# A change to a kernel

A Trainium2 kernel in Tile for eight cores. Each change is traced through the code before it is run; then its result is given, and at the end why.

## The inputs

From the reference program:

~~~python
D_MODEL = 1024
BATCH = 1
SEQ = 256
DEPTH = 2
PLE_DIM = 256
FOX_HEADS = 8
FOX_HEAD_DIM = 64
FOX_WIDTH = FOX_HEADS * FOX_HEAD_DIM
Q_BLOCK = 128
POOL_WINDOWS = (2, 4, 8, 16)
POOL_GROUPS = 4
POOL_GROUP_DIM = 128
POOL_WIDTH = POOL_GROUPS * POOL_GROUP_DIM
GDN_HEADS = 4
GDN_HEAD_DIM = 128
GDN_WIDTH = GDN_HEADS * GDN_HEAD_DIM
GDN_CONV = 4
GDN_CHUNK = 64
N_BRANCHES = 3
IN_SPLITS = (3 * FOX_WIDTH, FOX_HEADS, POOL_WIDTH, 3 * GDN_WIDTH, GDN_HEADS, GDN_HEADS, GDN_WIDTH, N_BRANCHES * D_MODEL)
IN_WIDTH = sum(IN_SPLITS)
PEER_HEADS = 8
PEER_KEYS = 128
PEER_N_EXPERTS = PEER_KEYS * PEER_KEYS
PEER_QUERY_DIM = 256
PEER_HALF = PEER_QUERY_DIM // 2
PEER_TOPK = 16
PEER_TOKEN_BLOCK = 128
DEEPNORM_ALPHA = (2 * DEPTH) ** 0.25
DEEPNORM_BETA = (8 * DEPTH) ** -0.25
LN_EPS = 1e-5
RMS_EPS = 1e-6
L2_EPS = 1e-6
kernel_name = "hybrid_fox_pool_gdn_peer_deepnorm"
~~~

The reference program's inputs, by name, type and shape, before any split over the cores:

~~~text
x: bfloat16 [1, 256, 1024]
p: bfloat16 [2, 1, 256, 256]
w_in: bfloat16 [2, 1024, 7184]
fox_fb: bfloat16 [2, 8]
pool_w: bfloat16 [2, 4, 128, 128]
pool_scale: bfloat16 [2, 512]
gdn_conv: bfloat16 [2, 4, 1, 1536]
gdn_a_log: bfloat16 [2, 4]
gdn_dt_bias: bfloat16 [2, 4]
gdn_norm: bfloat16 [2, 128]
w_branch: bfloat16 [2, 3, 512, 1024]
w_out: bfloat16 [2, 1024, 1024]
ln1_g: bfloat16 [2, 1024]
ln1_b: bfloat16 [2, 1024]
peer_wq: bfloat16 [2, 1024, 2048]
peer_k1: bfloat16 [2, 8, 128, 128]
peer_k2: bfloat16 [2, 8, 128, 128]
peer_u: bfloat16 [2, 16384, 1024]
peer_v: bfloat16 [2, 16384, 1024]
ple_gate: bfloat16 [2, 1024, 1024]
ple_proj: bfloat16 [2, 256, 1024]
ln2_g: bfloat16 [2, 1024]
ln2_b: bfloat16 [2, 1024]
~~~

## The kernel

This version passes the check below. Parts that the changes do not touch are left out, as marked.

~~~python
from contextlib import ExitStack
import ml_dtypes
import numpy as np
import concourse.bass as bass
from concourse import mybir
BF = mybir.dt.bfloat16
F32 = mybir.dt.float32
U32 = mybir.dt.uint32
A = mybir.AluOpType
AF = mybir.ActivationFunctionType
AXX = mybir.AxisListType.X
ALL = ("core_a", "core_b", "hbm")
PAIR = ("core_a", "core_b")
GROUPS = [list(range(8))]
NL = 2
ALPHA = 4 ** 0.25
NEG = -1e30
def input_shard_spec():
    return {
        "fox_fb": (None, ALL),
        "pool_w": (None, PAIR, None, "hbm"),
        "pool_scale": (None, ALL),
# ... lines 23 to 48 left out
    for lev in range(7):
# ... lines 50 to 57 left out
        src, dst = t[:, None], t[None, :]
# ... lines 59 to 66 left out
def kernel(tc, ins, outs):
    nc = tc.nc
    V, S, G, T, SP = nc.vector, nc.scalar, nc.gpsimd, nc.tensor, nc.sync
# ... lines 70 to 74 left out
    with ExitStack() as es:
# ... lines 76 to 85 left out
        def sb(shape, dt, name, pool=None, **k):
            return (pool or ap_).tile(shape, dt, name=name, tag=k.pop("tag", name), **k)
        def ps(shape, dt=F32, tag="p"):
            return psum[tag].tile(shape, dt, name="ps_" + tag, tag=tag)
        def exchange(dst, src, **pat):
            with tc.collective(replica_groups=GROUPS, shared_outs=[dst], sems=1) as cc:
                (recv,) = cc.sems
                inc = cc.remote_dma_broadcast_einops(dst, src, remote_sem=recv, **pat)
                cc.wait_inc(recv, inc, acquire=[dst])
        bulk = []
        gate = []
        def load(dst, src, pace=4):
            ins_ = SP.dma_start(out=dst, in_=src)
            ins_ = getattr(ins_, "ins", ins_)
            info = mybir.DependencyInfo(mybir.DependencyClass.Sync, mybir.DependencyReason.DATA)
            if gate:
                tc.add_manual_dep(ins_, gate[-1].name, info, reason="start of a bulk load")
            if len(bulk) >= pace:
                tc.add_manual_dep(ins_, bulk[-pace].name, info, reason="pace of bulk loads")
            bulk.append(ins_)
# ... lines 106 to 108 left out
        def preload(func):
            S.activation(junk[:], half1[:], func)
        def warm(n):
            p = ps([128, 512], tag="t")
            for _ in range(n):
                T.matmul(p[:], lhsT=wz[:, 0:128], rhs=wz[:], start=True, stop=True)
        AG = dict(repeat="R p f -> S p R f")
# ... lines 116 to 122 left out
        S.dma_start(out=mats[:, 0:4, :], in_=mats_d[:, 0:4, :])
        ident, fmask, dmask, tri = (mats[:, i, :] for i in range(4))
        rest0 = us0 = None
# ... lines 126 to 129 left out
        w_in = ins["w_in"]
        def load_w_in(l):
            def cols(dst, c0, n):
                load(dst, w_in[l, :, bass.ds(c0, n)].rearrange("(k p) c -> p k c", p=128), 2 if l else 6)
            wfba = sb([128, 8, 3], BF, f"wfba{l}", wp)
            wg = sb([128, 8, 448], BF, f"wg{l}", wp, tag="wg")
            wf = sb([128, 8, 192], BF, f"wf{l}", wp, tag="wf")
            wpl = sb([128, 8, 128], BF, f"wpl{l}", wp, tag="wpl")
            wgt = sb([128, 8, 384], BF, f"wgt{l}", wp, tag="wgt")
            cols(wfba[:, :, 2:3], h + 3596, 1)
            cols(wfba[:, :, 1:2], h + 3592, 1)
            cols(wg[:, :, 0:128], h * 128 + 2568, 128)
            cols(wfba[:, :, 0:1], pid + 1536, 1)
            if l == 0:
                cv = ins["gdn_conv"]
                def cvrow(dst, c0, n):
                    SP.dma_start(out=dst, in_=cv[:, :, 0, bass.ds(c0, n)].rearrange("l j c -> (l j) c"))
                cvrow(prow[0:8, :], h * 128 + 512, 128)
                cvrow(prow[8:16, :], h * 128, 128)
                cvrow(prow[16:24, 0:64], pid * 64 + 1024, 64)
                cvrow(prow[16:24, 64:128], h * 128 - (pid % 2) * 64 + 1088, 64)
                for i, n in enumerate(("fox_fb", "gdn_a_log", "gdn_dt_bias")):
                    S.dma_start(out=prs[:, i, :], in_=ins[n][:, 0:1].rearrange("l o -> o l").partition_broadcast(128))
            cols(wg[:, :, 128:256], h * 128 + 2056, 128)
            cols(wg[:, :, 256:320], pid * 64 + 3080, 64)
            cols(wg[:, :, 320:384], h * 256 - pid * 64 + 3144, 64)
            if l == 0:
                SP.dma_start(out=mats[:, 4:11, :], in_=mats_d[:, 4:11, :])
                for i, n in enumerate(("ln1_g", "ln1_b", "ln2_g", "ln2_b")):
                    SP.dma_start(out=prowb[2 * i : 2 * i + 2, :], in_=ins[n][:, :])
                SP.dma_start(out=prowb[8:10, 0:64], in_=ins["gdn_norm"][:, :])
                SP.dma_start(out=prowb[10:12, 64:128], in_=ins["pool_scale"][:, :])
            for i in range(3):
                cols(wf[:, :, i * 64 : i * 64 + 64], pid * 64 + 512 * i, 64)
            cols(wg[:, :, 384:448], pid * 64 + 3600, 64)
            cols(wpl[:], h * 128 + 1544, 128)
            for i in range(3):
                cols(wgt[:, :, i * 128 : i * 128 + 128], pid * 128 + 4112 + 1024 * i, 128)
            return wfba, wg, wf, wpl, wgt
# ... lines 169 to 189 left out
        hT = sb([128, 8, 256], BF, "hT", tag="hT0")
# ... lines 191 to 207 left out
        V.tensor_copy(prm[:], pprm[:])
        def make_diag(l, eng):
            dg = sb([128, 12, 128], BF, "dg")
            eng.tensor_tensor(
                dg[:].rearrange("p (c j) f -> p c j f", c=3),
                ident.unsqueeze(1).unsqueeze(1).to_broadcast([128, 3, 4, 128]),
                prm[:].rearrange("p (c l j) -> p l c j", c=3, l=2)[:, l].unsqueeze(3).to_broadcast([128, 3, 4, 128]),
                op=A.mult,
            )
            return dg
        dg = make_diag(0, G)
        ah = sb([128, 2, 128], F32, "ah0")
# ... lines 220 to 223 left out
        def late_setup():
            pprm = ps([128, 12], BF, "t")
            T.transpose(pprm[:], prowb[:], ident[0:12, 0:12])
            V.tensor_copy(prmb[:], pprm[:])
            V.tensor_scalar(zn[:], prmb[:, 8:10], 0.5, None, op0=A.mult)
            V.tensor_scalar(ah[:], xo[:], ALPHA, None, op0=A.mult)
        def load_rest_a(l):
            w = {}
            w["wbA"] = sb([128, 8, 128], BF, f"wbA{l}", wp, tag="wbA")
            w["wbB"] = sb([64, 8, 128], BF, f"wbB{l}", wp, tag="wbB")
            wb = ins["w_branch"]
            for n in range(3):
                dst = w["wbB"][:] if n == 2 else w["wbA"][n * 64 : n * 64 + 64]
                load(dst, wb[l, n].rearrange("(r p) c -> p r c", p=64))
            w["wpw"] = sb([128, 64], BF, f"wpw{l}", wp, tag="wpw")
            load(w["wpw"][:], ins["pool_w"][l, 0])
            w["kk"] = sb([128, 2, 128], BF, f"kk{l}", wp, tag="kk")
            load(w["kk"][:, 0], ins["peer_k1"][l, 0])
            load(w["kk"][:, 1], ins["peer_k2"][l, 0])
            w["plp"] = sb([128, 2, 128], BF, f"plp{l}", wp, tag="plp")
            load(w["plp"][:], ins["ple_proj"][l].rearrange("(k p) c -> p k c", p=128))
            w["pin"] = sb([128, 2, 256], BF, f"pin{l}", wp, tag="pin")
            load(w["pin"][:], ins["p"][l, 0].rearrange("(b p) c -> p b c", p=128))
            w["wo"] = sb([128, 8, 128], BF, f"wo{l}", wp, tag="wo")
            load(w["wo"][:], ins["w_out"][l].rearrange("(k p) c -> p k c", p=128))
            return w
        def load_rest_b(l, w):
            w["wq"] = sb([128, 8, 256], BF, f"wq{l}", wp, tag="wq")
            load(w["wq"][:], ins["peer_wq"][l].rearrange("(k p) c -> p k c", p=128))
            w["plg"] = sb([128, 8, 128], BF, f"plg{l}", wp, tag="plg")
            load(w["plg"][:], ins["ple_gate"][l].rearrange("(k p) c -> p k c", p=128))
            return w
        def load_u(l):
            us = []
            for j in range(16):
                u = sb([128, 1024], BF, f"u{l}_{j}", sp_, tag="v")
                load(u[:], ins["peer_u"][l, j * 128 : (j + 1) * 128, :])
                us.append(u)
            return us
        def load_v(l):
            vs = []
            for j in range(16):
                v = sb([128, 1024], BF, f"v{l}_{j}", sp_, tag="v")
                load(v[:], ins["peer_v"][l, j * 128 : (j + 1) * 128, :])
                vs.append(v)
            return vs
        def small(name, n=2, dt=F32):
            return sb([128, n], dt, name)
        def mixer(l, hT, ah, wts, dg, rest):
            wfba, wg, wf, wpl, wgt = wts
            L = {"rest": rest, "us": us0}
            def proj(dst, w, c0, n, ks=range(8)):
                for k in ks:
                    T.matmul(dst, lhsT=w[:, k, c0 : c0 + n], rhs=hT[:, k, :], start=k == 0, stop=k == 7)
            def blk(b):
                return slice(b * 128, b * 128 + 128)
            def fill_gen():
# ... lines 281 to 369 left out
                        pl1 = sb([128, 256], BF, "pl1")
# ... lines 371 to 386 left out
                for j in range(16):
                    if j == 3:
                        pg = prep_peer(l, L["rest"], L)
                        next(pg, None)
                        yield
                    if j == 5:
                        next(pg, None)
                    ut = sb([128, 8, 128], BF, f"ut{l}_{j}", up, tag="ut")
                    p = ps([128, 8, 128], BF, "t")
                    for k in range(8):
                        T.transpose(p[:, k, :], L["us"][j][:, k * 128 : (k + 1) * 128], ident)
                    (V.tensor_copy if j % 2 else S.copy)(ut[:], p[:])
                    L["uts"].append(ut)
                    yield
            fg = fill_gen()
            def fill(n):
                for _ in range(n):
                    if next(fg, "end") == "end":
                        break
            vT = sb([128, 256], BF, "vT")
            fqk = sb([64, 2, 256], BF, "fqk")
            fv = sb([128, 2, 64], BF, "fv")
            r = sb([128, 2, 128], BF, "rv")
            zg = sb([64, 256], F32, "zg")
            thg = sb([128, 3, 256], F32, "thg")
            xp = sb([128, 3, 260], BF, "xp")
# ... lines 413 to 419 left out
            X = sb([128, 2, 2], F32, "spx")
# ... lines 421 to 442 left out
            if l:
                gate.append(getattr(xc, "ins", xc))
                L["us"] = load_u(l)
                load_rest_b(l, L["rest"])
            def gcol(dst, kind, mat, b, start=False, stop=False):
                for i in range(2):
                    T.matmul(dst, lhsT=ghl[:, i, kind, b : b + 1].to_broadcast([128, 128]), rhs=mat, start=start and i == 0, stop=stop and i == 1)
# ... lines 450 to 452 left out
            kq = sb([128, 2, 256], BF, "kq")
            def conv(i):
                pc = ps([128, 256], tag="g")
                for j in range(4):
                    T.matmul(pc[:], lhsT=dg[:, 4 * i + j, :], rhs=xp[:, i, j : j + 256], start=j == 0, stop=j == 3)
                th = sb([128, 256], F32, f"thk{i}")
                S.activation(th[:], pc[:], AF.Tanh, scale=0.5)
                V.scalar_tensor_tensor(kq[:, i, :], th[:], 1.0, pc[:], op0=A.add, op1=A.mult)
# ... lines 461 to 500 left out
            BT = sb([128, 7, 2, 128], BF, "BT", tag="d4")
# ... lines 502 to 513 left out
            for lev in range(1, 7):
                P1s = []
                for b in range(2):
                    p1 = ps([128, 128], tag="g")
                    T.matmul(p1[:], lhsT=BT[:, lev, b, :], rhs=X2[b][0][:], start=True, stop=True)
                    P1 = sb([128, 128], BF, f"P1{b}")
                    S.activation(P1[:], p1[:], AF.Copy, scale=-1.0)
                    P1s.append(P1)
                if lev == 1:
                    pKQ = ps([128, 3, 128])
                    T.matmul(pKQ[:, 0:2, :].rearrange("p a b -> p (a b)"), lhsT=kq[:, 0, blk(0)], rhs=kq[:, 1, :], start=True, stop=True)
                    T.matmul(pKQ[:, 2, :], lhsT=kq[:, 0, blk(1)], rhs=kq[:, 1, blk(1)], start=True, stop=True)
                    Ap = sb([128, 3, 128], BF, "Ap")
                    V.scalar_tensor_tensor(Lp[:, 1, :], pKK[:, 1, :], ss[:, 0:1], dec[:, 1, :], op0=A.mult, op1=A.mult)
                else:
                    fill(2)
                for b in range(2):
                    P1, X = P1s[b], X2[b]
                    Xn = [None, None]
                    for c in range(2) if lev < 6 else (1,):
                        p2 = ps([128, 128], tag="g")
                        T.matmul(p2[:], lhsT=X[1][:] if c == 0 else P1[:], rhs=P1[:] if c == 0 else X[1][:], start=True, stop=False)
                        T.matmul(p2[:], lhsT=ident, rhs=X[c][:], start=False, stop=True)
                        Xn[c] = sb([128, 128], BF, f"Tx{b}{c}", tag=f"Tx{b}{c}{lev % 2}")
                        (S.copy if c and lev < 6 else V.tensor_copy)(Xn[c][:], p2[:])
                    X2[b] = Xn
                if lev == 1:
                    V.scalar_tensor_tensor(Ap[:, 0:2, :], pKQ[:, 0:2, :], ss[:, 0:1], dec[:, 0:2, :], op0=A.mult, op1=A.mult)
                    V.scalar_tensor_tensor(Ap[:, 2, :], pKQ[:, 2, :], ss[:, 1:2], dec[:, 2, :], op0=A.mult, op1=A.mult)
                fill(1)
            wv = sb([128, 2, 128], BF, "wv")
            pw = ps([128, 128], tag="g")
            T.matmul(pw[:], lhsT=X2[0][1][:], rhs=r[:, 0, :], start=True, stop=True)
# ... lines 547 to 550 left out
            cq = small("cq")
            V.tensor_scalar(cq[:], psq[:], 4e-6, 1.28e-4, op0=A.add, op1=A.mult)
            fill(1)
            po = ps([128, 2, 128], tag="g")
            pm = ps([128, 128], tag="g")
            T.matmul(pm[:], lhsT=Lp[:, 1, :], rhs=wv[:, 0, :], start=True, stop=True)
            r2 = sb([128, 128], BF, "r2")
# ... lines 558 to 563 left out
            T.matmul(po[:, 1, :], lhsT=Ap[:, 1, :], rhs=wv[:, 0, :], start=True, stop=False)
            fill(1)
            T.matmul(po[:, 1, :], lhsT=Ap[:, 2, :], rhs=wv[:, 1, :], start=False, stop=True)
            so = small("so")
            osq = sb([128, 2, 128], BF, "osq")
            for b in range(2):
                S.activation(osq[:, b, :], po[:, b, :], AF.Square, accum_out=so[:, b : b + 1])
            ft = small("ft")
            V.scalar_tensor_tensor(ft[:], so[:], 1.0 / 128, cq[:], op0=A.mult, op1=A.add)
            G.tensor_tensor(ft[:], ft[:], nhalf[:], op=A.pow)
            on = sb([128, 2, 64], BF, "on")
            for b in range(2):
                V.tensor_scalar(on[:, b, :], po[:, b, 0:64], ft[:, b : b + 1], None, op0=A.mult)
            fill(4)
            pon = ps([64, 256], BF, "g")
            for b in range(2):
                T.transpose(pon[:, blk(b)], on[:, b, :], ident)
            pl2 = sb([64, 256], BF, "pl2")
            V.tensor_tensor(pl2[:], pon[:], zg[:], op=A.mult)
            ag2 = sb([64, 8, 256], BF, "ag2", tag="c4")
            exchange(ag2[:], pl2[:], **AG)
            while "ag1" not in L:
                fill(1)
            def branch(w, a, lo, hi):
                p = ps([128, 256], tag="g")
                for R in range(8):
                    T.matmul(p[:], lhsT=w[lo:hi, R, :], rhs=a[lo:hi, R, :], start=R == 0, stop=R == 7)
                return p
            while L.get("gates", -1) < 1:
                fill(1)
            m0 = sb([128, 256], F32, "m0")
            m1 = sb([128, 256], F32, "m1")
            p = branch(rest["wbA"], L["ag1"], 0, 64)
            V.scalar_tensor_tensor(m0[:], thg[:, 0, :], 1.0, p[:], op0=A.add, op1=A.mult)
            p = branch(rest["wbA"], L["ag1"], 64, 128)
            V.scalar_tensor_tensor(m1[:], thg[:, 1, :], 1.0, p[:], op0=A.add, op1=A.mult)
            V.tensor_tensor(m0[:], m0[:], m1[:], op=A.add)
            while L.get("gates", -1) < 2:
                fill(1)
            p = branch(rest["wbB"], ag2, 0, 64)
            m2 = sb([128, 256], F32, "m2", tag="thv")
            V.scalar_tensor_tensor(m2[:], thg[:, 2, :], 1.0, p[:], op0=A.add, op1=A.mult)
            mg = sb([128, 256], BF, "mg")
            V.tensor_tensor(mg[:], m0[:], m2[:], op=A.add)
            mT = sb([128, 8, 256], BF, "mT", tag="b4")
            exchange(mT[:], mg[:], **AG)
            fill(5)
            y = sb([128, 2, 128], F32, "y")
            for b in range(2):
                p = ps([128, 128], tag="g")
                for k in range(8):
                    T.matmul(p[:], lhsT=mT[:, k, blk(b)], rhs=rest["wo"][:, k, :], start=k == 0, stop=k == 7)
                V.scalar_tensor_tensor(y[:, b, :], p[:], 0.5, ah[:, b, :], op0=A.mult, op1=A.add)
            L["fill"] = fill
            return y, L
        def ln_core(l, which, y, bs, gap):
            n = len(bs)
            b0 = bs[0]
            st = sb([128, 2, 6], F32, f"lnst{b0}")
            for i, b in enumerate(bs):
                V.bn_stats(st[:, i, :], y[:, b, :])
            sta = sb([128, 8, 12], F32, f"lnsta{b0}")
            exchange(sta[:, :, 0 : 6 * n], st[:, 0:n].rearrange("p a b -> p (a b)"), **AG)
            gap()
            mv = sb([128, 2, 2], F32, f"lnmv{b0}")
            for i in range(n):
                V.bn_aggr(mv[:, i, :], sta[:, :, 6 * i : 6 * i + 6])
            rstd = small(f"lnrstd{b0}")
            V.tensor_scalar(rstd[:, 0:n], mv[:, 0:n, 1], 1e-5, None, op0=A.add)
            G.tensor_tensor(rstd[:, 0:n], rstd[:, 0:n], nhalf[:, 0:n], op=A.pow)
            xh = sb([128, 2, 128], F32, f"xh{b0}")
            for i, b in enumerate(bs):
                V.tensor_scalar(xh[:, i, :], y[:, b, :], mv[:, i, 0:1], rstd[:, i : i + 1], op0=A.subtract, op1=A.mult)
            return xh
        def ln_rows(l, which, n):
            return [lnr[:, l, 2 * which + i, :].unsqueeze(1).to_broadcast([128, n, 128]) for i in range(2)]
        def ln_T(l, which, xh, n):
            p = [ps([128, 128], tag="g") for _ in range(n)]
            for i in range(n):
                T.transpose(p[i][:], xh[:, i, :], identf[:])
            c = which * 4 + l
            return p, prmb[:, c : c + 1], prmb[:, c + 2 : c + 3]
        def ln1(l, y, fill):
            xh = ln_core(l, 0, y, (0, 1), lambda: fill(4))
            hi = sb([128, 256], BF, "ho")
            hx = sb([128, 256], F32, "hx", tag="zg")
            lo = sb([128, 256], BF, "hl", tag="pl1")
            p, g, b = ln_T(l, 0, xh, 2)
            S.activation(hi[:, 0:128], p[0][:], AF.Identity, scale=g, bias=b)
            V.tensor_scalar(hi[:, 128:256], p[1][:], g, b, op0=A.mult, op1=A.add)
            S.activation(hx[:, 0:128], p[0][:], AF.Identity, scale=g, bias=b)
            V.tensor_scalar(hx[:, 128:256], p[1][:], g, b, op0=A.mult, op1=A.add)
            V.tensor_tensor(lo[:], hx[:], hi[:], op=A.subtract)
            hT = sb([128, 8, 256], BF, "hT", tag="hT1")
            hL = sb([128, 8, 256], BF, "hL", tag="a4")
            with tc.collective(replica_groups=GROUPS, shared_outs=[hT[:], hL[:]], sems=2) as cc:
                r1, r2 = cc.sems
                i1 = cc.remote_dma_broadcast_einops(hT[:], hi[:], remote_sem=r1, **AG)
                i2 = cc.remote_dma_broadcast_einops(hL[:], lo[:], remote_sem=r2, **AG)
                cc.wait_inc(r1, i1, acquire=[hT[:]])
                cc.wait_inc(r2, i2, acquire=[hL[:]])
            fill(30)
            ah = sb([128, 2, 128], F32, "ah", tag="ah1")
            rows = ln_rows(l, 0, 2)
            G.tensor_tensor(ah[:], xh[:], rows[0], op=A.mult)
            G.tensor_tensor(ah[:], ah[:], rows[1], op=A.add)
            return hT, ah, hL
        def ln2_block(l, y, b, last, hT, ah):
            xh = ln_core(l, 1, y, (b,), lambda: None)
            yield
            rows = ln_rows(l, 1, 1)
# ... lines 675 to 690 left out
            G.tensor_scalar(ah[:, b, :], ah[:, b, :], ALPHA, None, op0=A.mult)
        def prep_peer(l, rest, L):
            kT = sb([128, 2, 128], BF, "kT")
            p = ps([128, 2, 128], BF)
# ... lines 695 to 705 left out
            for b in range(2):
                for k in range(2):
                    T.matmul(pe[:, b, :], lhsT=pT[:, k, b * 128 : b * 128 + 128], rhs=rest["plp"][:, k, :], start=k == 0, stop=k == 1)
            pj = sb([128, 2, 128], F32, "pj")
            V.tensor_scalar(pj[:], pe[:], 0.5, None, op0=A.mult)
            L["prep"] = kT, pj
        def peer(l, hT, hL, ah, L):
            rest, uts = L["rest"], L["uts"]
            kT, pj = L["prep"]
            preload(AF.Gelu)
            gact = sb([128, 16, 256], BF, "gact")
            def act(j0, j1):
                for jp in range(j0, j1):
                    p = ps([128, 2, 256])
                    for jj in range(2):
                        for k in range(8):
                            T.matmul(p[:, jj, :], lhsT=uts[2 * jp + jj][:, k, :], rhs=hT[:, k, :], start=k == 0, stop=k == 7)
                    S.activation(gact[:, 2 * jp : 2 * jp + 2, :], p[:], AF.Gelu)
            qT = sb([128, 2, 256], BF, "qT", tag="kq")
            qL = sb([128, 2, 256], BF, "qL", tag="m0")
            pq = [ps([128, 256], tag="g") for _ in range(2)]
            for k in range(16):
                if k < 8:
                    for i in range(2):
                        T.matmul(pq[i][:], lhsT=rest["wq"][:, k, i * 128 : i * 128 + 128], rhs=hT[:, k, :], start=k == 0, stop=False)
            for i in range(2):
                for k in range(8):
                    T.matmul(pq[i][:], lhsT=rest["wq"][:, k, i * 128 : i * 128 + 128], rhs=hL[:, k, :], start=False, stop=k == 7)
                qc = S.copy(qT[:, i, :], pq[i][:])
                V.tensor_tensor(qL[:, i, :], pq[i][:], qT[:, i, :], op=A.subtract)
            gate.append(getattr(qc, "ins", qc))
            vs = load_v(l)
            nxt = None
            if l < NL - 1:
                nxt = (load_w_in(l + 1), make_diag(l + 1, G), load_rest_a(l + 1))
            act(0, 1)
            psc_ = [ps([128, 2, 128], tag="g") for _ in range(2)]
            for b in range(2):
                for i in range(2):
                    T.matmul(psc_[b][:, i, :], lhsT=qT[:, i, b * 128 : b * 128 + 128], rhs=kT[:, i, :], start=True, stop=False)
                    T.matmul(psc_[b][:, i, :], lhsT=qL[:, i, b * 128 : b * 128 + 128], rhs=kT[:, i, :], start=False, stop=True)
            d3s = {}
            def topk(b):
                vals = sb([128, 2, 16], F32, f"vals{b}")
                idx = sb([128, 2, 16], U32, f"idx{b}")
                tmp = sb([128, 2, 128], F32, f"tks{b}", tag=("m1", "zg")[b])
                for i in range(2):
                    s_, v_, x_, t_ = psc_[b][:, i, :], vals[:, i, :], idx[:, i, :], tmp[:, i, :]
                    V.max(v_[:, 0:8], s_)
                    yield
                    V.match_replace(t_, v_[:, 0:8], s_, NEG)
                    yield
                    V.max(v_[:, 8:16], t_)
                    yield
                cand = sb([128, 16, 16], F32, f"cand{b}", tag=("dec", "pr")[b])
                V.tensor_tensor(
                    cand[:],
                    vals[:, 0, :].unsqueeze(2).to_broadcast([128, 16, 16]),
                    vals[:, 1, :].unsqueeze(1).to_broadcast([128, 16, 16]),
                    op=A.add,
                )
                yield
                for i in range(2):
                    s_, v_, x_, t_ = psc_[b][:, i, :], vals[:, i, :], idx[:, i, :], tmp[:, i, :]
                    V.max_index(x_[:, 0:8], v_[:, 0:8], s_)
                    yield
                    V.max_index(x_[:, 8:16], v_[:, 8:16], t_)
                    yield
                xr = sb([128, 2, 16, 16], BF, f"xr{b}", tag=("xr", "m0")[b])
                S.copy(xr[:], idx[:].unsqueeze(3).to_broadcast([128, 2, 16, 16]))
                tv = sb([128, 16], F32, f"tv{b}")
                pos = sb([128, 16], U32, f"pos{b}")
                ctmp = sb([128, 256], F32, f"ctmp{b}", tag=("thv", "ctmp")[b])
                c_ = cand[:].rearrange("p a b -> p (a b)")
                V.max(tv[:, 0:8], c_)
                yield
                V.match_replace(ctmp[:], tv[:, 0:8], c_, NEG)
                yield
                V.max(tv[:, 8:16], ctmp[:])
                yield
                V.max_index(pos[:, 0:8], tv[:, 0:8], c_)
                yield
                V.max_index(pos[:, 8:16], tv[:, 8:16], ctmp[:])
                yield
                ntm = small(f"ntm{b}", 1)
                V.tensor_scalar(ntm[:], tv[:, 0:1], -0.5, None, op0=A.mult)
                yield
                wt = sb([128, 16], F32, f"wt{b}")
                wsum = small(f"wsum{b}", 1)
                th = sb([128, 16], F32, f"wth{b}")
                S.activation(th[:], tv[:], AF.Tanh, bias=ntm[:], scale=0.5)
                G.tensor_scalar(wt[:], th[:], 1.0, None, op0=A.add)
                G.tensor_scalar(th[:], th[:], -1.0, 1.0, op0=A.mult, op1=A.add)
                kd = sb([128, 2, 16], U32, f"kd{b}")
                V.tensor_scalar(kd[:, 0, :], pos[:], 4, None, op0=A.logical_shift_right)
                yield
                V.tensor_scalar(kd[:, 1, :], pos[:], 15, None, op0=A.bitwise_and)
                yield
                kf = sb([128, 2, 16], BF, f"kf{b}")
                V.tensor_copy(kf[:], kd[:])
                yield
                eq = sb([128, 2, 16, 16], BF, f"eq{b}", tag=("eq", "fqk")[b])
                V.tensor_tensor(
                    eq[:],
                    kf[:].unsqueeze(2).to_broadcast([128, 2, 16, 16]),
                    iorep[:, 0:16, :].unsqueeze(1).to_broadcast([128, 2, 16, 16]),
                    op=A.is_equal,
                )
                yield
                V.tensor_tensor(eq[:], eq[:], xr[:], op=A.mult)
                yield
                R3 = sb([128, 3, 16], BF, f"R3{b}")
                V.reciprocal(th[:], th[:])
                yield
                with nc.allow_low_precision(reason="one nonzero term per sum"):
                    V.tensor_reduce(R3[:, 0:2, :], eq[:].rearrange("p a m c -> p a c m"), axis=AXX, op=A.add)
                yield
                G.tensor_tensor(wt[:], wt[:], th[:], op=A.mult)
                V.tensor_reduce(wsum[:], wt[:], axis=AXX, op=A.add)
                yield
                V.reciprocal(wsum[:], wsum[:])
                yield
                V.tensor_scalar(R3[:, 2, :], wt[:], wsum[:], None, op0=A.mult)
                yield
                pr3 = ps([16, 3, 128], BF, "t")
                for f in range(3):
                    T.transpose(pr3[:, f, :], R3[:, f, :], ident)
                src3 = sb([16, 8, 3, 16], BF, f"src3{b}")
                V.tensor_copy(src3[:], pr3[:].rearrange("p f (s t) -> p s f t", s=8))
                yield
                d3 = sb([128, 3, 16], BF, f"d3{b}")
                exchange(d3[:].rearrange("p a b -> p (a b)"), src3[:].rearrange("p s f t -> p s (f t)"), rearrange="R j S f -> S (R j) f")
                d3s[b] = d3
            Wr, OO = {}, {}
            def onehots(b):
                def bc(f):
                    return d3s[b][:, f, :].unsqueeze(1).to_broadcast([128, 128, 16])
                O2 = sb([128, 128, 16], BF, "O2", tag="a4")
                V.tensor_tensor(O2[:], iorep[:], bc(1), op=A.is_equal)
                O1 = sb([128, 128, 16], BF, "O1", tag="b4")
                V.tensor_tensor(O1[:], iorep[:], bc(0), op=A.is_equal)
                OO[b] = O2, O1
                yield
                V.tensor_tensor(O1[:], O1[:], bc(2), op=A.mult)
            def build_w(b):
                O2, O1 = OO[b]
                Ws = sb([128, 8, 16, 16], BF, f"Ws{b}", tag=("d4", "Ws1")[b])
                for q in range(4):
                    p = ps([128, 4, 128], tag="g")
                    for t in range(4):
                        T.matmul(p[:, t, :], lhsT=O2[:, :, 4 * q + t], rhs=O1[:, :, 4 * q + t], start=True, stop=True)
                    dst = Ws[:].rearrange("p s i t -> p t (s i)")[:, 4 * q : 4 * q + 4, :]
                    (V.tensor_copy if q == 3 else S.copy)(dst, p[:])
                wr = sb([128, 8, 256], BF, f"Wr{b}", tag=("c4", "Wr1")[b])
                exchange(wr[:], Ws[:].rearrange("p s i t -> p s (i t)"), **A2A)
                Wr[b] = wr
            def gate_mul(b):
                gb = gact[:, :, b * 128 : b * 128 + 128].rearrange("p j (r t) -> p j r t", t=16)
                wb = Wr[b][:].rearrange("p r (j t) -> p j r t", t=16)
                for q in range(4):
                    V.tensor_tensor(gb[:, 4 * q : 4 * q + 4], gb[:, 4 * q : 4 * q + 4], wb[:, 4 * q : 4 * q + 4], op=A.mult)
            base = sb([128, 2, 128], F32, "base", tag="thz")
            def ple():
                ppg = ps([128, 2, 128])
                for b in range(2):
                    for k in range(8):
                        T.matmul(ppg[:, b, :], lhsT=hT[:, k, b * 128 : b * 128 + 128], rhs=rest["plg"][:, k, :], start=k == 0, stop=k == 7)
                thp = sb([128, 2, 128], F32, "thp", tag="kqs")
                S.activation(thp[:], ppg[:], AF.Tanh, scale=0.5)
                G.tensor_tensor(base[:], thp[:], pj[:], op=A.mult)
                G.tensor_tensor(base[:], base[:], pj[:], op=A.add)
                V.scalar_tensor_tensor(base[:], ah[:], ALPHA, base[:], op0=A.mult, op1=A.add)
            def step(g):
                next(g, None)
            tk = [topk(0), topk(1)]
            order = [0] * 3 + [0, 1] * 60
            n_act = 1
            for n, b in enumerate(order):
                if n % 9 == 0 and n_act < 6:
                    act(n_act, n_act + 1)
                    n_act += 1
                step(tk[b])
            for _ in onehots(0):
                pass
            act(6, 7)
            build_w(0)
            oh1 = onehots(1)
            next(oh1)
            act(7, 8)
            ple()
            gate_mul(0)
            next(oh1, None)
            y = sb([128, 2, 128], F32, "y2", tag="y")
            frs = []
            nhT = nah = None
            if l < NL - 1:
                nhT = sb([128, 8, 256], BF, "hT", tag="hT0")
                nah = sb([128, 2, 128], F32, "ah", tag="ah0")
            def finish(b):
                p = ps([128, 128], tag="g")
                for R in range(8):
                    T.matmul(p[:], lhsT=ident, rhs=frs[b][:, R, :], start=R == 0, stop=R == 7)
                V.tensor_tensor(y[:, b, :], base[:, b, :], p[:], op=A.add)
                yield from ln2_block(l, y, b, l == NL - 1, nhT, nah)
            fin0 = finish(0)
            for b in range(2):
                fo = sb([128, 8, 128], BF, f"fo{b}", tag=("thg", "e2")[b])
                pv = [ps([128, 512]) for _ in range(2)]
                for j in range(16):
                    if b == 0 and j == 4:
                        build_w(1)
                    if b and j == 6:
                        next(fin0, None)
                    if b and j == 13:
                        next(fin0, None)
                    for hf in range(2):
                        T.matmul(pv[hf][:], lhsT=gact[:, j, b * 128 : b * 128 + 128], rhs=vs[j][:, hf * 512 : hf * 512 + 512], start=j == 0, stop=j == 15)
                for hf in range(2):
                    (S.copy if hf else V.tensor_copy)(fo[:].rearrange("p s c -> p (s c)")[:, hf * 512 : hf * 512 + 512], pv[hf][:])
                fr = sb([128, 8, 128], BF, f"fr{b}")
                exchange(fr[:], fo[:], **A2A)
                frs.append(fr)
                if b == 0:
                    gate_mul(1)
            if l < NL - 1:
                warm(8)
            for _ in finish(1):
                if l < NL - 1:
                    warm(6)
            if l < NL - 1:
                warm(8)
            return nhT, nah, nxt
        rest0 = load_rest_a(0)
        us0 = load_u(0)
        for i, n in enumerate(("ln1_g", "ln1_b", "ln2_g", "ln2_b")):
            SP.dma_start(out=lnr[:, :, i, :], in_=ins[n][:, :].partition_broadcast(128))
        load_rest_b(0, rest0)
        with tc.manual_schedule(engines={mybir.EngineType.PE, mybir.EngineType.DVE, mybir.EngineType.Activation}):
            nxt = (w0, dg, rest0)
            for l in range(NL):
                y, L = mixer(l, hT, ah, *nxt)
                hT, ah, hL = ln1(l, y, L["fill"])
                hT, ah, nxt = peer(l, hT, hL, ah, L)
~~~

## The check

Each version is built for the chip and then run in the instruction-level simulator with its race detector on. The run must end, and the outputs must be finite and agree with the reference within bounds. A version can fail by a data race, a semaphore race, a deadlock, NaN or inf, wrong values, a read of memory that it has not written, or a refusal by the build. The simulator fills memory that was never written with NaN and refuses most reads of bytes that still belong to an earlier tile. Tile gives a tile its slot at its first write; tiles of one tag take their slots in the order in which the code first writes them, while other ready work may be reordered; a deadlock over slots is found when the kernel is built.

## Change 1, to the kernel above

~~~diff
--- before.py
+++ after.py
@@ -395,7 +395,7 @@
                     p = ps([128, 8, 128], BF, "t")
                     for k in range(8):
                         T.transpose(p[:, k, :], L["us"][j][:, k * 128 : (k + 1) * 128], ident)
-                    (V.tensor_copy if j % 2 else S.copy)(ut[:], p[:])
+                    (V.tensor_copy if j % 2 and not L.get("act_only") else S.copy)(ut[:], p[:])
                     L["uts"].append(ut)
                     yield
             fg = fill_gen()
@@ -526,7 +526,7 @@
                     Ap = sb([128, 3, 128], BF, "Ap")
                     V.scalar_tensor_tensor(Lp[:, 1, :], pKK[:, 1, :], ss[:, 0:1], dec[:, 1, :], op0=A.mult, op1=A.mult)
                 else:
-                    fill(2)
+                    fill(2 if lev < 6 else 1)
                 for b in range(2):
                     P1, X = P1s[b], X2[b]
                     Xn = [None, None]
@@ -540,7 +540,8 @@
                 if lev == 1:
                     V.scalar_tensor_tensor(Ap[:, 0:2, :], pKQ[:, 0:2, :], ss[:, 0:1], dec[:, 0:2, :], op0=A.mult, op1=A.mult)
                     V.scalar_tensor_tensor(Ap[:, 2, :], pKQ[:, 2, :], ss[:, 1:2], dec[:, 2, :], op0=A.mult, op1=A.mult)
-                fill(1)
+                if lev < 5:
+                    fill(1)
             wv = sb([128, 2, 128], BF, "wv")
             pw = ps([128, 128], tag="g")
             T.matmul(pw[:], lhsT=X2[0][1][:], rhs=r[:, 0, :], start=True, stop=True)
@@ -574,7 +575,7 @@
             on = sb([128, 2, 64], BF, "on")
             for b in range(2):
                 V.tensor_scalar(on[:, b, :], po[:, b, 0:64], ft[:, b : b + 1], None, op0=A.mult)
-            fill(4)
+            fill(2)
             pon = ps([64, 256], BF, "g")
             for b in range(2):
                 T.transpose(pon[:, blk(b)], on[:, b, :], ident)
@@ -600,6 +601,7 @@
             V.tensor_tensor(m0[:], m0[:], m1[:], op=A.add)
             while L.get("gates", -1) < 2:
                 fill(1)
+            fill(2)
             p = branch(rest["wbB"], ag2, 0, 64)
             m2 = sb([128, 256], F32, "m2", tag="thv")
             V.scalar_tensor_tensor(m2[:], thg[:, 2, :], 1.0, p[:], op0=A.add, op1=A.mult)
@@ -643,25 +645,30 @@
                 T.transpose(p[i][:], xh[:, i, :], identf[:])
             c = which * 4 + l
             return p, prmb[:, c : c + 1], prmb[:, c + 2 : c + 3]
-        def ln1(l, y, fill):
-            xh = ln_core(l, 0, y, (0, 1), lambda: fill(4))
-            hi = sb([128, 256], BF, "ho")
-            hx = sb([128, 256], F32, "hx", tag="zg")
-            lo = sb([128, 256], BF, "hl", tag="pl1")
-            p, g, b = ln_T(l, 0, xh, 2)
-            S.activation(hi[:, 0:128], p[0][:], AF.Identity, scale=g, bias=b)
-            V.tensor_scalar(hi[:, 128:256], p[1][:], g, b, op0=A.mult, op1=A.add)
-            S.activation(hx[:, 0:128], p[0][:], AF.Identity, scale=g, bias=b)
-            V.tensor_scalar(hx[:, 128:256], p[1][:], g, b, op0=A.mult, op1=A.add)
-            V.tensor_tensor(lo[:], hx[:], hi[:], op=A.subtract)
+        def ln1(l, y, L):
+            def gap():
+                L["act_only"] = True
+                L["fill"](3)
+                L["act_only"] = False
+            xh = ln_core(l, 0, y, (0, 1), gap)
+            fill = L["fill"]
+            p, g, b_ = ln_T(l, 0, xh, 2)
             hT = sb([128, 8, 256], BF, "hT", tag="hT1")
             hL = sb([128, 8, 256], BF, "hL", tag="a4")
-            with tc.collective(replica_groups=GROUPS, shared_outs=[hT[:], hL[:]], sems=2) as cc:
-                r1, r2 = cc.sems
-                i1 = cc.remote_dma_broadcast_einops(hT[:], hi[:], remote_sem=r1, **AG)
-                i2 = cc.remote_dma_broadcast_einops(hL[:], lo[:], remote_sem=r2, **AG)
-                cc.wait_inc(r1, i1, acquire=[hT[:]])
-                cc.wait_inc(r2, i2, acquire=[hL[:]])
+            hls = []
+            for b in range(2):
+                hl = sb([128, 2, 128], BF, f"hl{b}", tag=("pl1", "hl1")[b])
+                hx = sb([128, 128], F32, f"hx{b}")
+                S.activation(hl[:, 0], p[b][:], AF.Identity, scale=g, bias=b_)
+                V.tensor_scalar(hx[:], p[b][:], g, b_, op0=A.mult, op1=A.add)
+                V.tensor_tensor(hl[:, 1], hx[:], hl[:, 0], op=A.subtract)
+                hls.append(hl)
+            dst = [(hL if c else hT)[:, :, 128 * b : 128 * b + 128] for b in range(2) for c in range(2)]
+            with tc.collective(replica_groups=GROUPS, shared_outs=dst, sems=4) as cc:
+                sems = cc.sems
+                incs = [cc.remote_dma_broadcast_einops(dst[i], hls[i // 2][:, i % 2, :], remote_sem=sems[i], **AG) for i in range(4)]
+                for i in range(4):
+                    cc.wait_inc(sems[i], incs[i], acquire=[dst[i]])
             fill(30)
             ah = sb([128, 2, 128], F32, "ah", tag="ah1")
             rows = ln_rows(l, 0, 2)
@@ -714,36 +721,47 @@
             kT, pj = L["prep"]
             preload(AF.Gelu)
             gact = sb([128, 16, 256], BF, "gact")
-            def act(j0, j1):
-                for jp in range(j0, j1):
+            def act_gen():
+                for jp in range(8):
                     p = ps([128, 2, 256])
                     for jj in range(2):
                         for k in range(8):
                             T.matmul(p[:, jj, :], lhsT=uts[2 * jp + jj][:, k, :], rhs=hT[:, k, :], start=k == 0, stop=k == 7)
-                    S.activation(gact[:, 2 * jp : 2 * jp + 2, :], p[:], AF.Gelu)
-            qT = sb([128, 2, 256], BF, "qT", tag="kq")
-            qL = sb([128, 2, 256], BF, "qL", tag="m0")
-            pq = [ps([128, 256], tag="g") for _ in range(2)]
-            for k in range(16):
-                if k < 8:
-                    for i in range(2):
-                        T.matmul(pq[i][:], lhsT=rest["wq"][:, k, i * 128 : i * 128 + 128], rhs=hT[:, k, :], start=k == 0, stop=False)
-            for i in range(2):
-                for k in range(8):
-                    T.matmul(pq[i][:], lhsT=rest["wq"][:, k, i * 128 : i * 128 + 128], rhs=hL[:, k, :], start=False, stop=k == 7)
-                qc = S.copy(qT[:, i, :], pq[i][:])
-                V.tensor_tensor(qL[:, i, :], pq[i][:], qT[:, i, :], op=A.subtract)
-            gate.append(getattr(qc, "ins", qc))
-            vs = load_v(l)
-            nxt = None
-            if l < NL - 1:
-                nxt = (load_w_in(l + 1), make_diag(l + 1, G), load_rest_a(l + 1))
-            act(0, 1)
-            psc_ = [ps([128, 2, 128], tag="g") for _ in range(2)]
-            for b in range(2):
+                            if k % 4 == 3:
+                                if jj and k == 7:
+                                    S.activation(gact[:, 2 * jp : 2 * jp + 2, :], p[:], AF.Gelu)
+                                yield
+            ag = act_gen()
+            clk = {"v": 0.0, "p": 0.0}
+            def pe_to(t):
+                while clk["p"] < t:
+                    if next(ag, 0) == 0:
+                        break
+                    clk["p"] += 0.56
+            psc_ = []
+            for b in range(2):
+                pq = ps([128, 2, 128], tag="g")
                 for i in range(2):
-                    T.matmul(psc_[b][:, i, :], lhsT=qT[:, i, b * 128 : b * 128 + 128], rhs=kT[:, i, :], start=True, stop=False)
-                    T.matmul(psc_[b][:, i, :], lhsT=qL[:, i, b * 128 : b * 128 + 128], rhs=kT[:, i, :], start=False, stop=True)
+                    for c in range(2):
+                        for k in range(8):
+                            T.matmul(pq[:, i, :], lhsT=rest["wq"][:, k, i * 128 : i * 128 + 128], rhs=(hL if c else hT)[:, k, b * 128 : b * 128 + 128], start=c == 0 and k == 0, stop=c == 1 and k == 7)
+                qT = sb([128, 2, 128], BF, f"qT{b}")
+                qL = sb([128, 2, 128], BF, f"qL{b}")
+                qc = S.copy(qT[:], pq[:])
+                V.tensor_tensor(qL[:], pq[:], qT[:], op=A.subtract)
+                if b == 0:
+                    gate.append(getattr(qc, "ins", qc))
+                    vs = load_v(l)
+                    nxt = None
+                    if l < NL - 1:
+                        nxt = (load_w_in(l + 1), make_diag(l + 1, G), load_rest_a(l + 1))
+                    pe_to(0.5)
+                pc = ps([128, 2, 128], tag="t")
+                for i in range(2):
+                    T.matmul(pc[:, i, :], lhsT=qT[:, i, :], rhs=kT[:, i, :], start=True, stop=False)
+                    T.matmul(pc[:, i, :], lhsT=qL[:, i, :], rhs=kT[:, i, :], start=False, stop=True)
+                psc_.append(pc)
+            clk["p"] = 3.0
             d3s = {}
             def topk(b):
                 vals = sb([128, 2, 16], F32, f"vals{b}")
@@ -752,11 +770,11 @@
                 for i in range(2):
                     s_, v_, x_, t_ = psc_[b][:, i, :], vals[:, i, :], idx[:, i, :], tmp[:, i, :]
                     V.max(v_[:, 0:8], s_)
-                    yield
+                    yield 0.2
                     V.match_replace(t_, v_[:, 0:8], s_, NEG)
-                    yield
+                    yield 0.2
                     V.max(v_[:, 8:16], t_)
-                    yield
+                    yield 0.2
                 cand = sb([128, 16, 16], F32, f"cand{b}", tag=("dec", "pr")[b])
                 V.tensor_tensor(
                     cand[:],
@@ -764,13 +782,13 @@
                     vals[:, 1, :].unsqueeze(1).to_broadcast([128, 16, 16]),
                     op=A.add,
                 )
-                yield
+                yield 0.34
                 for i in range(2):
                     s_, v_, x_, t_ = psc_[b][:, i, :], vals[:, i, :], idx[:, i, :], tmp[:, i, :]
                     V.max_index(x_[:, 0:8], v_[:, 0:8], s_)
-                    yield
+                    yield 0.2
                     V.max_index(x_[:, 8:16], v_[:, 8:16], t_)
-                    yield
+                    yield 0.2
                 xr = sb([128, 2, 16, 16], BF, f"xr{b}", tag=("xr", "m0")[b])
                 S.copy(xr[:], idx[:].unsqueeze(3).to_broadcast([128, 2, 16, 16]))
                 tv = sb([128, 16], F32, f"tv{b}")
@@ -778,32 +796,30 @@
                 ctmp = sb([128, 256], F32, f"ctmp{b}", tag=("thv", "ctmp")[b])
                 c_ = cand[:].rearrange("p a b -> p (a b)")
                 V.max(tv[:, 0:8], c_)
-                yield
+                yield 0.34
                 V.match_replace(ctmp[:], tv[:, 0:8], c_, NEG)
-                yield
+                yield 0.34
                 V.max(tv[:, 8:16], ctmp[:])
-                yield
+                yield 0.34
                 V.max_index(pos[:, 0:8], tv[:, 0:8], c_)
-                yield
+                yield 0.34
                 V.max_index(pos[:, 8:16], tv[:, 8:16], ctmp[:])
-                yield
+                yield 0.34
                 ntm = small(f"ntm{b}", 1)
                 V.tensor_scalar(ntm[:], tv[:, 0:1], -0.5, None, op0=A.mult)
-                yield
+                yield 0.34
                 wt = sb([128, 16], F32, f"wt{b}")
                 wsum = small(f"wsum{b}", 1)
                 th = sb([128, 16], F32, f"wth{b}")
                 S.activation(th[:], tv[:], AF.Tanh, bias=ntm[:], scale=0.5)
-                G.tensor_scalar(wt[:], th[:], 1.0, None, op0=A.add)
-                G.tensor_scalar(th[:], th[:], -1.0, 1.0, op0=A.mult, op1=A.add)
                 kd = sb([128, 2, 16], U32, f"kd{b}")
                 V.tensor_scalar(kd[:, 0, :], pos[:], 4, None, op0=A.logical_shift_right)
-                yield
+                yield 0.1
                 V.tensor_scalar(kd[:, 1, :], pos[:], 15, None, op0=A.bitwise_and)
-                yield
+                yield 0.1
                 kf = sb([128, 2, 16], BF, f"kf{b}")
                 V.tensor_copy(kf[:], kd[:])
-                yield
+                yield 0.1
                 eq = sb([128, 2, 16, 16], BF, f"eq{b}", tag=("eq", "fqk")[b])
                 V.tensor_tensor(
                     eq[:],
@@ -811,28 +827,32 @@
                     iorep[:, 0:16, :].unsqueeze(1).to_broadcast([128, 2, 16, 16]),
                     op=A.is_equal,
                 )
-                yield
+                yield 0.34
                 V.tensor_tensor(eq[:], eq[:], xr[:], op=A.mult)
-                yield
+                yield 0.34
                 R3 = sb([128, 3, 16], BF, f"R3{b}")
+                V.tensor_scalar(wt[:], th[:], 1.0, None, op0=A.add)
+                V.tensor_scalar(th[:], th[:], -1.0, 1.0, op0=A.mult, op1=A.add)
                 V.reciprocal(th[:], th[:])
-                yield
+                yield 0.1
                 with nc.allow_low_precision(reason="one nonzero term per sum"):
                     V.tensor_reduce(R3[:, 0:2, :], eq[:].rearrange("p a m c -> p a c m"), axis=AXX, op=A.add)
-                yield
-                G.tensor_tensor(wt[:], wt[:], th[:], op=A.mult)
+                yield 0.6
+                V.tensor_tensor(wt[:], wt[:], th[:], op=A.mult)
                 V.tensor_reduce(wsum[:], wt[:], axis=AXX, op=A.add)
-                yield
+                yield 0.1
                 V.reciprocal(wsum[:], wsum[:])
-                yield
+                yield 0.1
                 V.tensor_scalar(R3[:, 2, :], wt[:], wsum[:], None, op0=A.mult)
-                yield
+                yield 0.1
                 pr3 = ps([16, 3, 128], BF, "t")
                 for f in range(3):
                     T.transpose(pr3[:, f, :], R3[:, f, :], ident)
+                d3s["src"] = b
+                yield 0.0
                 src3 = sb([16, 8, 3, 16], BF, f"src3{b}")
                 V.tensor_copy(src3[:], pr3[:].rearrange("p f (s t) -> p s f t", s=8))
-                yield
+                yield 0.3
                 d3 = sb([128, 3, 16], BF, f"d3{b}")
                 exchange(d3[:].rearrange("p a b -> p (a b)"), src3[:].rearrange("p s f t -> p s (f t)"), rearrange="R j S f -> S (R j) f")
                 d3s[b] = d3
@@ -859,10 +879,10 @@
                 wr = sb([128, 8, 256], BF, f"Wr{b}", tag=("c4", "Wr1")[b])
                 exchange(wr[:], Ws[:].rearrange("p s i t -> p s (i t)"), **A2A)
                 Wr[b] = wr
-            def gate_mul(b):
+            def gate_mul(b, qs=range(4)):
                 gb = gact[:, :, b * 128 : b * 128 + 128].rearrange("p j (r t) -> p j r t", t=16)
                 wb = Wr[b][:].rearrange("p r (j t) -> p j r t", t=16)
-                for q in range(4):
+                for q in qs:
                     V.tensor_tensor(gb[:, 4 * q : 4 * q + 4], gb[:, 4 * q : 4 * q + 4], wb[:, 4 * q : 4 * q + 4], op=A.mult)
             base = sb([128, 2, 128], F32, "base", tag="thz")
             def ple():
@@ -872,29 +892,40 @@
                         T.matmul(ppg[:, b, :], lhsT=hT[:, k, b * 128 : b * 128 + 128], rhs=rest["plg"][:, k, :], start=k == 0, stop=k == 7)
                 thp = sb([128, 2, 128], F32, "thp", tag="kqs")
                 S.activation(thp[:], ppg[:], AF.Tanh, scale=0.5)
-                G.tensor_tensor(base[:], thp[:], pj[:], op=A.mult)
-                G.tensor_tensor(base[:], base[:], pj[:], op=A.add)
+                V.scalar_tensor_tensor(base[:], thp[:], 1.0, pj[:], op0=A.add, op1=A.mult)
                 V.scalar_tensor_tensor(base[:], ah[:], ALPHA, base[:], op0=A.mult, op1=A.add)
             def step(g):
-                next(g, None)
+                d = next(g, None)
+                if d is None:
+                    return False
+                clk["v"] += d
+                pe_to(clk["v"])
+                return True
             tk = [topk(0), topk(1)]
-            order = [0] * 3 + [0, 1] * 60
-            n_act = 1
-            for n, b in enumerate(order):
-                if n % 9 == 0 and n_act < 6:
-                    act(n_act, n_act + 1)
-                    n_act += 1
-                step(tk[b])
+            while d3s.get("src") is None and step(tk[0]):
+                pass
+            for _ in range(2):
+                step(tk[1])
+            while step(tk[0]):
+                pass
+            for _ in range(9):
+                step(tk[1])
             for _ in onehots(0):
+                clk["v"] += 1.6
+                pe_to(clk["v"])
+            clk["v"] += 0.2
+            pe_to(clk["v"])
+            build_w(0)
+            clk["p"] += 1.2
+            while step(tk[1]):
                 pass
-            act(6, 7)
-            build_w(0)
-            oh1 = onehots(1)
-            next(oh1)
-            act(7, 8)
-            ple()
-            gate_mul(0)
-            next(oh1, None)
+            clk["v"] += 1.6
+            pe_to(clk["v"])
+            pe_to(99.0)
+            gate_mul(0, range(3))
+            for _ in onehots(1):
+                pass
+            gate_mul(0, (3,))
             y = sb([128, 2, 128], F32, "y2", tag="y")
             frs = []
             nhT = nah = None
@@ -927,6 +958,7 @@
                 frs.append(fr)
                 if b == 0:
                     gate_mul(1)
+                    ple()
             if l < NL - 1:
                 warm(8)
             for _ in finish(1):
@@ -936,13 +968,13 @@
                 warm(8)
             return nhT, nah, nxt
         rest0 = load_rest_a(0)
+        load_rest_b(0, rest0)
         us0 = load_u(0)
         for i, n in enumerate(("ln1_g", "ln1_b", "ln2_g", "ln2_b")):
             SP.dma_start(out=lnr[:, :, i, :], in_=ins[n][:, :].partition_broadcast(128))
-        load_rest_b(0, rest0)
         with tc.manual_schedule(engines={mybir.EngineType.PE, mybir.EngineType.DVE, mybir.EngineType.Activation}):
             nxt = (w0, dg, rest0)
             for l in range(NL):
                 y, L = mixer(l, hT, ah, *nxt)
-                hT, ah, hL = ln1(l, y, L["fill"])
+                hT, ah, hL = ln1(l, y, L)
                 hT, ah, nxt = peer(l, hT, hL, ah, L)
~~~

### Trace

1. Hunks, in order.
 - `fill_gen`: the copy into `ut` goes to ScalarE when `L["act_only"]` is set.
 - Level loop: `fill(2 if lev < 6 else 1)`, and the closing `fill(1)` only for `lev < 5`.
 - `fill(4)` before `pon` becomes `fill(2)`; a `fill(2)` is added before the `wbB` branch.
 - `ln1`: takes `L`; the gap is three fills; `hl{b}` (tags `pl1`, `hl1`) and `hx{b}` replace `ho`, `hl` and the old `hx`; one collective has four semaphores and four half-width destinations.
 - `peer`: `act` becomes `act_gen`; there is one `pq` (tag `g`) per block; `qT{b}` and `qL{b}` are new tags; scores `pc` move from PSUM tag `g` to `t`; gate and loads follow block 0's copy.
 - `topk`: yields carry times; GpSimd work on `wt`/`th` moves to VectorE; a yield falls between `pr3` and `src3`; `d3s["src"]` is new.
 - `gate_mul` takes `qs`; `ple` fuses two operations and moves after `gate_mul(1)`; the driver is rewritten.
 - `load_rest_b(0, rest0)` moves ahead of `load_u(0)`.

2. Fill counts. The old level loop made 5·2 + 6·1 = 16 calls; the new one makes 4·2 + 1 + 4 = 13. With `fill(2)` before `pon`, five fewer calls precede `pl2`. Does anything consume an item that has not been emitted? `ag1` has `while "ag1" not in L`, and `thg` has the two `gates` loops. After gate 2 the old budget was 5 + 4 + 30 = 39; the new one is 2 + 5 + 3 + 30 = 40. The visible tail is 16 `ut` items plus the extra yield at `j == 3`, so 17. So `uts` reaches index 15 whenever the old budget sufficed.

3. `zg` is read at `V.tensor_tensor(pl2[:], pon[:], zg[:], op=A.mult)`, and its writer is left out. It may be in `fill_gen`, where five fewer fills could matter, or in straight-line code. The printed lines do not decide it, and this remains a residual risk.

4. `act_only`. The expression parses as `V.tensor_copy if (j % 2 and not act_only) else S.copy`. The flag goes into the same dictionary that the generator reads, and is cleared after three fills. ScalarE may read PSUM and write SBUF, so the copy is legal.

5. New `fill(2)` before `branch(rest["wbB"], …)`. Is a PSUM tile left open across it? Both earlier `p` tiles were consumed by the `m0` and `m1` instructions, and the next `p` is allocated afterwards. No caller-held `g` slot spans the fill.

6. `ln1` data. For b = 0, ScalarE writes `hl[:, 0]`, VectorE writes `hx`, then `hl[:, 1]` is `hx - hl[:, 0]`; b = 1 uses other tiles. Each source is written before its send. Both engines read bank `p[b]`; the Trainium skill's PSUM page says two engines on one bank and quadrant collide, reads included. Neither access is inside a critical section, so Tile's same-bank dependency between engines orders them.

7. Destinations. `dst` is, in order, hT 0:128, hL 0:128, hT 128:256 and hL 128:256, each [128, 8, 128] with row step 256. The sources are `hls[0][:,0]`, `hls[0][:,1]`, `hls[1][:,0]` and `hls[1][:,1]`, matching index by index. The four regions are disjoint and cover both tiles. Could one send's increments satisfy another's wait? Each has `sems[i]`, waited with `incs[i]`, so no. A strided destination already occurs as `sta[:, :, 0 : 6 * n]` with n = 1.

8. Tags. `hl0` has 256 BF elements, 512 bytes, equal to `pl1`. New tags are `hl1` 512, `hx0/1` 1024, `qT0/1` 1024 and `qL0/1` 1024 bytes per partition, with `ho` 512 gone: about 3 KiB net per buffer. The pool sizes are not printed, so no total can be formed.

9. `pq`. For i = 0 the 16 matmuls run start on c = 0, k = 0 and stop on c = 1, k = 7; then i = 1 starts in the same bank. The start clears written-bits, not data, and group 0 has finished, so its sums survive. `pc` likewise closes each i before the next. `qL` reads one PSUM tensor and one SBUF tensor, which is legal.

10. `act_gen`. Each jp yields at k = 3 and 7 for jj = 0 and 1: four yields, 32 in all. The jj = 0 group ends before jj = 1 starts. Gelu is emitted before jp's last yield. Interleaved PE work uses other tiles. `pe_to(99.0)`: yielded values are None, and `None == 0` is false; the clock advances at most 32·0.56 = 17.92 beyond its resets, so the generator runs to exhaustion. All of `gact` is emitted before `gate_mul(0, …)`.

11. PSUM tag `t`, the main deadlock suspicion. The first writes are `pc0`, `pc1`, `pr3(0)`, `pr3(1)`. By `pr3(0)`, every `psc_[0]` reader is already emitted (the last is `max_index` with i = 1; the second-half call reads `t_`). `psc_[1]` is still live, because its later reads follow `src3(0)` on VectorE. So two slots are needed: `pr3(0)` can take `pc0`'s slot. With one slot, PE would wait on reads queued behind the `src3(0)` copy, a cycle.

12. The slot count of `t` is in omitted lines. The printed old code needs only one live `t` tile, so two is plausible for pipelined transposes but unproved. With two, each `pr3` follows releases already queued: after 2 + 9 = 11 steps of `tk[1]`, its last `max_index` into `idx` is issued (3 + 3 + 1 + 4 = 11). Hence `pr3(1)` also proceeds.

13. Driver. `yield 0.0` returns 0.0, and `step` tests `d is None`, so it does not end early. `d3s["src"]` becomes 0 and `d3s.get("src") is None` turns false; keys 0 and 1 are separate. `while step(tk[0])` runs past `src3` to the exchange, so `d3s[0]` exists before `onehots(0)`. Likewise `while step(tk[1])` precedes `onehots(1)`.

14. Reuse of `a4` and `b4`. `hL`'s last readers are the block 1 `pq` matmuls, before O2(0). `build_w(0)` is emitted before `onehots(1)`, so O2 and O1 have their readers queued before replacement. The exchange order is now d3(0), Wr0, d3(1), Wr1, the same on every core; Wr0 needs nothing from `topk(1)`.

15. `topk` arithmetic. ScalarE writes `th = tanh`; VectorE then computes wt = th + 1 and th = 1 − th, the reciprocal, the product, the sum. `wt` reads `th` before the overwrite, so the values are unchanged. `xr1` in `m0` is written after mixer's last read of `m0`.

16. `ple`. (thp + 1)·pj equals thp·pj + pj. It is emitted after `gate_mul(1)` with b = 0, and `base` is first read by `fin0` at b = 1, j = 6. `ppg` uses tag `p` after both `pv` copies are queued. `hT`, `ah`, `plg` and `pj` have no later writer by then.

17. Loads. Moving `gate` to block 0's copy leaves every layer 0 reader of the `load_rest_a` and `load_w_in` tiles earlier in code; `wq` and `plg` are not among them. `load_rest_b(0, …)` moves forward, with pacing only on older loads.

18. Weighing. No printed line gives a certain fault. The riskiest new access is `pr3(0)` on tag `t` beside the live `psc_[1]`; `psc_[0]`'s already queued `max_index` reads close it if `t` has two slots. The unseen `t` count, the writer of `zg` and the SBUF total remain. The forecast is a pass, with deadlock the likeliest alternative.

Verdict before the run: it passes the check (chance of passing: 80 in 100).

### Result

The version passed the check.

## Why change 1 passed

A near version read memory that it had not written, or went out of bounds:

~~~text
concourse.bass_interp.WorkerFailure: Worker process crashed during simulation: 1 (exit code 1), 2 (exit code 1), 4 (exit code 1), 6 (exit code 1), 8 (exit code 1)
Worker 1 raised RuntimeError: Attempt to read data for sbuf tensor gact_1131 (id: 184) accessed memory that's uninitialized
(The other workers' errors are in this exception's `raised`, and on stderr.)
~~~

From that version to this one:

~~~diff
--- before.py
+++ after.py
@@ -880,8 +880,8 @@
                 exchange(wr[:], Ws[:].rearrange("p s i t -> p s (i t)"), **A2A)
                 Wr[b] = wr
-            def gate_mul(b):
+            def gate_mul(b, qs=range(4)):
                 gb = gact[:, :, b * 128 : b * 128 + 128].rearrange("p j (r t) -> p j r t", t=16)
                 wb = Wr[b][:].rearrange("p r (j t) -> p j r t", t=16)
-                for q in range(4):
+                for q in qs:
                     V.tensor_tensor(gb[:, 4 * q : 4 * q + 4], gb[:, 4 * q : 4 * q + 4], wb[:, 4 * q : 4 * q + 4], op=A.mult)
             base = sb([128, 2, 128], F32, "base", tag="thz")
@@ -922,11 +922,9 @@
             clk["v"] += 1.6
             pe_to(clk["v"])
-            gate_mul(0)
-            clk["v"] += 1.3
-            pe_to(clk["v"])
-            ple()
+            pe_to(99.0)
+            gate_mul(0, range(3))
             for _ in onehots(1):
                 pass
-            pe_to(99.0)
+            gate_mul(0, (3,))
             y = sb([128, 2, 128], F32, "y2", tag="y")
             frs = []
@@ -961,4 +959,5 @@
                 if b == 0:
                     gate_mul(1)
+                    ple()
             if l < NL - 1:
                 warm(8)
~~~

The tightest place is `gact`: the schedule emits its Gelu writes from a generator paced by a modelled clock, while `gate_mul(0` reads and rewrites block 0's columns. By the code, Tile orders a read only behind writes already emitted, so every `act_gen` piece that a read needs must be drawn first. `pe_to(99.0)` guarantees it: it runs until `next(ag, 0) == 0`, so all 32 pieces and all eight Gelu calls precede `gate_mul(0, range(3))`.

The near version called `gate_mul(0)` straight after `pe_to(clk["v"])`, and `pe_to(99.0)` only after `onehots(1)`. Its clock there: each `topk` adds 6.66, so 13.32 + 1.6 + 0.2 + 1.6 = 16.72. `clk["p"]` starts at 3.0 and gains 1.2, so 23 pieces follow the one drawn by `pe_to(0.5)`: 24 of 32, six of eight Gelu calls. Rows j = 0 to 11 are written, and q = 3 of `gate_mul` reads 12 to 15. The message says `gact_1131` was read uninitialized, which fits; it does not name the row.

On a chip. No chip run of this version is shown, and a pass in the simulator leaves that open.

The trace in hindsight. The forecast was right. Step 10 decided it: the generator runs to exhaustion under `pe_to(99.0)`, and 32·0.56 = 17.92 recounts. Step 18 nevertheless ranked `pr3(0)` on tag `t` as the riskiest access, while the near run failed at `gact`. The pass settles the doubts left in steps 3, 8 and 12: the writer of `zg` is early enough, the space suffices, and `t` has no slot deadlock. Step 2's "whenever the old budget sufficed" rested on the left-out part of `fill_gen`, as steps 3 and 12 rested on left-out lines.

To carry over. When a change emits writes from a generator paced by estimated times, count how many pieces are drawn before each reader is emitted, and look for an unconditional drain ahead of the first reader of the whole buffer.
